# A change to a kernel

A Trainium2 kernel in Tile for eight cores. Each change is traced through the code before it is run; then its result is given, and at the end why.

## The inputs

From the reference program:

~~~python
D_MODEL = 1024
BATCH = 1
SEQ = 1024
DEPTH = 1
MIX_WIDTH = D_MODEL
POOL_WIDTH = MIX_WIDTH // 2
POOL_WINDOWS = (2, 4, 8, 16)
N_POOL_GROUPS = len(POOL_WINDOWS)
POOL_GROUP = POOL_WIDTH // N_POOL_GROUPS
NA_WIDTH = MIX_WIDTH - POOL_WIDTH
NA_HEAD_DIM = 64
NA_HEADS = NA_WIDTH // NA_HEAD_DIM
GRID_W = 64
WIN_ROWS = 8
WIN_COLS = 16
COL_BLOCK = 16
COL_BAND = 2 * WIN_COLS
N_COL_BLOCKS = GRID_W // COL_BLOCK
D_FF = 4 * D_MODEL
IN_WIDTH = POOL_WIDTH + 3 * NA_WIDTH
EPS = 1e-6
kernel_name = "hybrid_pool_neighbourhood_attn_block"
_drawn_inputs = setup_float32
def setup_float32(seed: int = 0) -> dict:
    key = jax.random.key(0)
    ks = jax.random.split(key, 12)
    f32 = jnp.float32
    x = jax.random.normal(ks[0], (BATCH, SEQ, D_MODEL), f32)
    norm_mix_g = 1.0 + 0.02 * jax.random.normal(ks[1], (DEPTH, D_MODEL), f32)
    w_in = jax.random.normal(ks[2], (DEPTH, D_MODEL, IN_WIDTH), f32) * D_MODEL ** -0.5
    w_pool = jax.random.normal(ks[3], (DEPTH, N_POOL_GROUPS, POOL_GROUP, POOL_GROUP), f32) * POOL_GROUP ** -0.5
    pool_scale = 1.0 + 0.1 * jax.random.normal(ks[4], (DEPTH, POOL_WIDTH), f32)
    rpb = 0.5 * jax.random.normal(ks[5], (DEPTH, NA_HEADS, 2 * WIN_ROWS - 1, 2 * WIN_COLS - 1), f32)
    w_out = jax.random.normal(ks[6], (DEPTH, MIX_WIDTH, D_MODEL), f32) * MIX_WIDTH ** -0.5
    norm_mlp_g = 1.0 + 0.02 * jax.random.normal(ks[7], (DEPTH, D_MODEL), f32)
    w_up = jax.random.normal(ks[8], (DEPTH, D_MODEL, D_FF), f32) * D_MODEL ** -0.5
    w_down = jax.random.normal(ks[9], (DEPTH, D_FF, D_MODEL), f32) * D_FF ** -0.5
    final_g = 1.0 + 0.02 * jax.random.normal(ks[10], (D_MODEL,), f32)
    return {"x": x, "norm_mix_g": norm_mix_g, "w_in": w_in, "w_pool": w_pool,
            "pool_scale": pool_scale, "rpb": rpb, "w_out": w_out,
            "norm_mlp_g": norm_mlp_g, "w_up": w_up, "w_down": w_down,
            "final_g": final_g}
def setup_float32(seed=0):
    import zlib
    import numpy as np
    out = dict(_drawn_inputs(seed))
    spreads = {}
    factors = {'norm_mix_g': 4.407, 'norm_mlp_g': 3.445, 'final_g': 2.916}
    for name, (base, spread) in spreads.items():
        noise = np.random.default_rng([zlib.crc32(name.encode()), seed]).standard_normal(out[name].shape)
        drawn = base * np.exp(spread * noise) if base else spread * noise
        out[name] = __import__('jax').numpy.asarray(drawn.astype(out[name].dtype))
    for name, factor in factors.items():
        out[name] = (out[name] * factor).astype(out[name].dtype)
    return out
def setup_inputs():
    return {k: jnp.asarray(v).astype(jnp.bfloat16) for k, v in setup_float32(0).items()}
~~~

## The kernel

This version passes the check below.

~~~python
import numpy as np
import ml_dtypes
import concourse.bass as bass
from concourse import mybir
from concourse.libnrt import PhysicalAddress, get_dma_mask_from_physical, logical_to_physical_core_id
ALL = ("core_a", "core_b", "hbm")
WINDOWS = (2, 4, 8, 16)
NEG = -1e30
EPS = 1e-6
BAND = ((0, 24), (8, 32), (24, 32), (40, 24))
STAGES = ((0, 32), (32, 32), (64, 32), (96, 32))
def input_shard_spec():
    return {"x": (None, ALL, None), "rpb": (None, ALL, None, None),
            "w_up": (None, None, "hbm"), "w_down": (None, "hbm", None)}
def pool_tables():
    T = 1024
    t = np.arange(T)
    tab = np.zeros((4, 128, 5, 128), np.float32)
    for g, w in enumerate(WINDOWS):
        lo = np.clip(t - w // 2, 0, T)
        hi = np.clip(t - w // 2 + w, 0, T)
        s = np.arange(T)[:, None]
        B = ((s >= lo[None]) & (s < hi[None])) / (hi - lo)[None].astype(np.float32)
        B = B - np.eye(T, dtype=np.float32)
        tab[g, :, 0] = B[0:128, 0:128]
        tab[g, :, 1] = B[128:256, 128:256]
        tab[g, :, 2] = B[896:1024, 896:1024]
        tab[g, :, 3] = B[128:256, 256:384]
        tab[g, :, 4] = B[256:384, 128:256]
    return tab.reshape(512, 640).astype(ml_dtypes.bfloat16)
def mask_table():
    t = np.zeros((64, 160), np.float32)
    kr, kc, qc, qr = t[:, 0:16], t[:, 16:80], t[:, 80:144].reshape(64, 4, 16), t[:, 144:160].reshape(64, 2, 8)
    for jb in range(4):
        for c in range(16):
            qc[np.clip(16 * jb + 15 - c - 8, 0, 48), jb, c] = 1
    for hb in range(2):
        for r in range(8):
            qr[49 + np.clip(8 * hb + 7 - r - 4, 0, 8), hb, r] = 1
    for v in range(49):
        kc[v] = np.where((np.arange(64) >= v) & (np.arange(64) < v + 16), 0.0, NEG)
    for w in range(9):
        kr[49 + w] = np.where((np.arange(16) >= w) & (np.arange(16) < w + 8), 0.0, NEG)
    return np.concatenate([kr, kc, qc.reshape(64, 64), qr.reshape(64, 16)], 1).astype(ml_dtypes.bfloat16)
def const_table():
    e = np.eye(128, dtype=np.float32)
    z = np.zeros((128, 64), np.float32)
    c = [e, z]
    for b, w in BAND:
        c += [e.reshape(128, 2, 64)[:, :, b:b + w].reshape(128, 2 * w), z[:, 0:64 - 2 * w], z]
    p = np.arange(128)
    c += [(p[:, None] % m == p[None] % m).astype(np.float32) for m in sorted({m for _, m in STAGES})]
    return np.concatenate(c, 1).astype(ml_dtypes.bfloat16)
def kernel(tc, ins, outs):
    nc = tc.nc
    f32, bf, f32r = mybir.dt.float32, mybir.dt.bfloat16, mybir.dt.float32r
    AF, OP, AX, ET = mybir.ActivationFunctionType, mybir.AluOpType, mybir.AxisListType, mybir.EngineType
    GROUPS = [list(range(8))]
    PE, ACT, DVE, POOL, SP = nc.tensor, nc.scalar, nc.vector, nc.gpsimd, nc.sync
    def after(a, b):
        tc.add_manual_dep(
            a.ins, b.ins.name,
            mybir.DependencyInfo(mybir.DependencyClass.Sync, mybir.DependencyReason.DATA),
            reason="order")
    ctab = nc.inline_tensor(const_table(), name="ctab")
    ptab = nc.inline_tensor(pool_tables(), name="ptab")
    mtab = nc.inline_tensor(mask_table(), name="mtab")
    rpd = nc.dram_tensor("rpd", [24, 64], bf)
    pid = SP.partition_id()
    with tc.sbuf_pool(name="sb", bufs=1) as sb, tc.sbuf_pool(name="wk", bufs=2) as wk, \
            tc.psum_pool(name="ps", bufs=1, reuse_waits="tile") as pp, \
            tc.manual_schedule(engines={ET.PE, ET.Activation, ET.DVE, ET.Pool, ET.SP}):
        def tile(name, shape, dt=bf, tag=None):
            return sb.tile(shape, dt, name=name, tag=tag or name)
        def bank(tag, dt=f32):
            n = {"S": 3, "pt": 2, "ot": 2, "pl": 1}[tag]
            return pp.tile([128, 512 if dt == f32 else 1024], dt, name=f"{tag}b", tag=tag, bufs=n)
        hAt = tile("hAt", [128, 4, 8, 2, 128])
        Zp = tile("Zp", [64, 8, 128])
        Z = tile("Z", [128, 9, 128])
        hP = tile("hP", [128, 8, 128])
        pr = [tile(f"pr{n}", [128, 8 * m], f32) for n, (_, m) in enumerate(STAGES)]
        fa = [tile(f"fa{w}", [128, 4, 1024]) for w in range(2)]
        cm = tc.collective(replica_groups=GROUPS, sems=11 + 2 * len(STAGES),
                           shared_outs=[hAt[:], Zp[:], Z[0:64, 1:9], Z[64:128, 0:8], hP[:], *(t[:] for t in pr), fa[0][:], fa[1][:]])
        cc = cm.__enter__()
        x_sb = tile("x_sb", [128, 1024])
        eps = tile("eps", [128, 1], f32)
        root = tile("root", [128, 1], f32)
        DVE.memset(eps[:], EPS)
        for n in range(2):
            ACT.dma_start(out=x_sb[:, 512 * n:512 * n + 512], in_=ins["x"][0, :, 512 * n:512 * n + 512])
            if n == 0:
                ACT.activation(root[:], eps[:], AF.Sqrt)
        cst = tile("cst", [128, 704 + 128 * len({m for _, m in STAGES})])
        ACT.dma_start(out=cst[:, 0:128], in_=ctab[:, 0:128])
        ident = cst[:, 0:128]
        gv1 = tile("gv1", [8, 128])
        ACT.dma_start(out=gv1[:], in_=ins["norm_mix_g"][0].rearrange("(a p) -> a p", p=128))
        pad = tile("pad", [24, 64])
        qT = tile("qT", [128, 8, 128], f32r, "q4")
        kT = tile("kT", [128, 16, 64], f32r, "k4")
        vb = tile("vb", [128, 4, 4, 66])
        zero = tile("zero", [128, 384])
        DVE.memset(zero[:], 0.0)
        DVE.memset(pad[:], 0.0)
        DVE.memset(vb[:, :, :, 64:66], 1.0)
        gv = tile("gv", [12, 128])
        POOL.dma_start(out=pad[4:19, 16:47], in_=ins["rpb"][0, 0])
        POOL.dma_start(out=gv[0:8, :], in_=ins["norm_mlp_g"][0].rearrange("(a p) -> a p", p=128))
        POOL.dma_start(out=gv[8:12, :], in_=ins["pool_scale"][0].rearrange("(a p) -> a p", p=128))
        win = ins["w_in"][0].rearrange("(a p) f -> p a f", p=128)
        wqk = tile("wqk", [128, 8, 128])
        wvu = tile("wvu", [128, 8, 128])
        SP.dma_start(out=wqk[:, :, 0:64], in_=win[:, :, bass.ds(pid * 64 + 512, 64)])
        SP.dma_start(out=wqk[:, :, 64:128], in_=win[:, :, bass.ds(pid * 64 + 1024, 64)])
        msk = tile("msk", [128, 160])
        SP.dma_start(out=msk[64:128], in_=mtab[:, :])
        SP.dma_start(out=wvu[:, :, 0:64], in_=win[:, :, bass.ds(pid * 64, 64)])
        SP.dma_start(out=wvu[:, :, 64:128], in_=win[:, :, bass.ds(pid * 64 + 1536, 64)])
        ss = tile("ss", [128, 6], f32)
        h = tile("h", [128, 1024])
        hs = tile("hs", [128, 1024])
        for n in range(2):
            lo = 512 * n
            ACT.activation(h[:, lo:lo + 256], x_sb[:, lo:lo + 256], AF.Square, scale=1.0 / 32, accum_out=ss[:, n:n + 1])
            DVE.scalar_tensor_tensor(h[:, lo + 256:lo + 512], x_sb[:, lo + 256:lo + 512], 1.0 / 1024, x_sb[:, lo + 256:lo + 512],
                                     OP.mult, OP.mult, accum_out=ss[:, 2 + n:3 + n])
        DVE.scalar_tensor_tensor(ss[:, 4:5], ss[:, 0:1], EPS, ss[:, 2:3], OP.add, OP.add)
        DVE.tensor_tensor(ss[:, 5:6], ss[:, 4:5], ss[:, 3:4], OP.add)
        ACT.activation(root[:], ss[:, 1:2], AF.Sqrt, bias=ss[:, 5:6])
        rstd = tile("rstd", [128, 1], f32)
        DVE.reciprocal(rstd[:], root[:])
        PIECES = (0, 2, 1, 3)
        for n, i in enumerate(PIECES):
            sl = slice(256 * i, 256 * i + 256)
            if n in (0, 2):
                DVE.tensor_scalar(hs[:, sl], x_sb[:, sl], rstd[:], None, OP.mult)
            else:
                ACT.activation(hs[:, sl], x_sb[:, sl], AF.Copy, scale=rstd[:])
        def dummies(n, tag="pt"):
            warm = bank(tag)
            for _ in range(n):
                PE.matmul(warm[:, 0:384], zero[:, 0:128], zero[:], start=True, stop=True)
        g = tile("g", [128, 12], f32)
        g1 = tile("g1", [128, 8], f32)
        hT = tile("hT", [128, 4, 2, 128])
        dummies(12, "pl")
        gp = bank("pt", bf)
        PE.transpose(gp[:, 0:8], gv1[:], ident[0:8, 0:8])
        DVE.tensor_copy(g1[:], gp[:, 0:8])
        for n, i in enumerate(PIECES):
            hps = bank(("S", "S", "S", "pt")[n], bf)[:, 0:256].rearrange("p (a t) -> p a t", a=2)
            for a in range(2):
                PE.transpose(hps[:, a, :], hs[:, (2 * i + a) * 128:(2 * i + a + 1) * 128], ident)
            for a in range(2):
                if a:
                    ACT.activation(hT[:, i, a], hps[:, a], AF.Copy, scale=g1[:, 2 * i + a:2 * i + a + 1])
                else:
                    DVE.tensor_scalar(hT[:, i, a], hps[:, a], g1[:, 2 * i + a:2 * i + a + 1], None, OP.mult)
        gp = bank("pt", bf)
        PE.transpose(gp[:, 0:12], gv[:], ident[0:12, 0:12])
        dummies(7, "pl")
        DVE.tensor_copy(g[:], gp[:, 0:12])
        ACT.activation(root[:], eps[:], AF.Exp)
        CHUNKS = ((0, 0, 1), (0, 1, 2), (2, 0, 2), (1, 0, 2), (3, 0, 1), (3, 1, 2))
        ag = (*cc.sems[0:5], cc.sems[-1])
        for n, (i, a0, a1) in enumerate(CHUNKS):
            inc = cc.remote_dma_broadcast_einops(hAt[:, i, :, a0:a1], hT[:, i, a0:a1], remote_sem=ag[n],
                                                 repeat="R p a t -> S p R a t")
            if n == 1:
                trig = cc.last_trigger
        for n, (i, a0, a1) in enumerate(CHUNKS):
            cc.wait_inc(ag[n], inc, acquire=[hAt[:, i, :, a0:a1]])
        SP.dma_start(out=rpd[:, :], in_=pad[:])
        mk = msk[64:128]
        DVE.tensor_tensor(kT[64:128], mk[:, 0:16].unsqueeze(2).to_broadcast([64, 16, 64]),
                          mk[:, 16:80].unsqueeze(1).to_broadcast([64, 16, 64]), OP.add)
        for hb in range(2):
            DVE.tensor_tensor(qT[64:128, 4 * hb:4 * hb + 4].rearrange("p j (r c) -> p j r c", r=8),
                              mk[:, 80:144].rearrange("p (j c) -> p j c", j=4).unsqueeze(2).to_broadcast([64, 4, 8, 16]),
                              mk[:, 144 + 8 * hb:152 + 8 * hb].unsqueeze(1).unsqueeze(3).to_broadcast([64, 4, 8, 16]), OP.add)
        U = tile("U", [128, 16, 48])
        for r in range(8):
            d = SP.dma_start(out=U[16 * r:16 * r + 16], in_=bass.AP(tensor=rpd, offset=64 * r, ap=[[1, 16], [64, 16], [1, 48]]))
            if r == 0:
                after(d, trig)
        wout = tile("wout", [128, 8, 1024])
        wup = [tile(f"wup{i}", [128, 8, 512]) for i in range(4)]
        wdn = [tile(f"wdn{i}", [128, 4, 1024]) for i in range(4)]
        sizes = sorted({m for _, m in STAGES})
        gfin = {m: tile(f"gfin{m}", [128, 8 * m]) for m in sizes}
        wo = ins["w_out"][0].rearrange("(a p) f -> p a f", p=128)
        wu = ins["w_up"][0].rearrange("(a p) f -> p a f", p=128)
        wd = ins["w_down"][0].rearrange("(a p) f -> p a f", p=128)
        chunks = [(wout[:, 2 * i:2 * i + 2], wo[:, 2 * i:2 * i + 2]) for i in range(4)]
        for i in range(8):
            hh = i % 2
            chunks.append((wup[i // 2][:, :, 256 * hh:256 * hh + 256], wu[:, :, 256 * i:256 * i + 256]))
        for i in range(8):
            chunks.append((wdn[i // 2][:, 2 * (i % 2):2 * (i % 2) + 2], wd[:, 2 * i:2 * i + 2]))
        for m in sizes:
            for q in range(128 // m):
                chunks.append((gfin[m][m * q:m * q + m], ins["final_g"][8 * m * q:8 * m * q + 8 * m].partition_broadcast(m)))
        chunks = iter(chunks)
        def bulk(n, ev=None):
            for _ in range(n):
                o, s = next(chunks)
                d = SP.dma_start(out=o, in_=s)
                if ev is not None:
                    after(d, ev)
        SP.dma_start(out=cst[:, 128:], in_=ctab[:, 128:])
        bulk(1)
        B = tile("B", [128, 5, 128])
        SP.dma_start(out=B[:], in_=ptab[bass.ds((pid // 2) * 128, 128), :].rearrange("p (s t) -> p s t", s=5))
        bulk(1)
        wpool = tile("wpool", [64, 8, 128])
        SP.dma_start(out=wpool[:], in_=ins["w_pool"][0].rearrange("g (h c) d -> c (g h) d", h=2))
        bulk(2)
        qk = [bank("pt"), bank("pl")]
        vu = [bank("ot"), bank("ot")]
        def do_qk(n):
            i = PIECES[n]
            for b, a in ((0, 0), (1, 0), (0, 1), (1, 1)):
                m = PE.matmul(qk[b][:], wqk[:, 2 * i + a, :], hAt[:, i, 4 * b:4 * b + 4, a, :],
                              start=(n == 0 and a == 0), stop=(n == 3 and a == 1))
        def do_vu(n, parts=(0, 1)):
            i = PIECES[n]
            for a in parts:
                for j in range(8):
                    PE.matmul(vu[j // 4][:, 128 * (j % 4):128 * (j % 4) + 128], hAt[:, i, j, a, :], wvu[:, 2 * i + a, :],
                              start=(n == 0 and a == 0 and j % 4 == 0), stop=(n == 3 and a == 1), skip_group_check=True)
        do_qk(0)
        do_vu(0)
        do_qk(1)
        do_vu(1, (0,))
        do_qk(2)
        do_qk(3)
        do_vu(1, (1,))
        do_vu(2, (0,))
        uv = tile("uv", [128, 8, 128])
        for hb in range(2):
            ACT.copy(kT[0:64, 8 - 8 * hb:16 - 8 * hb], qk[1 - hb][64:128].rearrange("p (r c) -> p r c", r=8))
            DVE.tensor_scalar(qT[0:64, 4 * hb:4 * hb + 4].rearrange("p j (r c) -> p j r c", r=8),
                              qk[hb][0:64].rearrange("p (r j c) -> p j r c", r=8, j=4)[:, :, ::-1, ::-1], 0.125, None, OP.mult)
        OT = tile("OT", [64, 8, 128])
        pT = tile("pT", [64, 8, 128])
        S, P, pt, PT, O, Ob, nm = ({} for _ in range(7))
        obs = [tile(f"ob{i}", [128, 128]) for i in range(2)]
        for o in obs:
            POOL.memset(o[:, 64:128], 0.0)
        def fA(j):
            hb, jb = j // 4, j % 4
            b, w = BAND[jb]
            S[j] = bank("S")[:, 0:12 * w]
            PE.matmul(S[j], qT[:, j, :], kT[:, 4 * hb:4 * hb + 12, b:b + w], start=True, stop=False)
            c0 = (16, 8, 8, 8)[jb]
            m = PE.matmul(S[j], ident, U[:, 4 - 4 * hb:16 - 4 * hb, c0:c0 + w], start=False, stop=True)
            if j == 3:
                bulk(1, m)
        def fM(j):
            nm[j] = wk.tile([128, 1], f32, name="nm", bufs=3)
            DVE.tensor_reduce(nm[j][:], S[j], AX.X, OP.max, negate=True)
        def fE(j):
            P[j] = wk.tile([128, 384], bf, name="P", bufs=3)[:, 0:12 * BAND[j % 4][1]]
            ACT.activation(P[j], S[j], AF.Exp, bias=nm[j][:])
        def fB(j):
            w = 4 * BAND[j % 4][1]
            pt[j] = bank("pt", bf)[0:w, 0:384].rearrange("p (c q) -> p c q", c=3)
            for c in range(3):
                PE.transpose(pt[j][:, c, :], P[j][:, w * c:w * c + w], ident)
        def fBc(j):
            PT[j] = wk.tile([128, 3, 128], bf, name="PT", bufs=2)[0:4 * BAND[j % 4][1]]
            ACT.copy(PT[j], pt[j])
        def fC(j):
            hb, jb = j // 4, j % 4
            O[j] = bank("ot")[:, 0:65]
            for c in range(3):
                PE.matmul(O[j], PT[j][:, c, :], vb[0:4 * BAND[jb][1], jb, hb + c, 0:65], start=(c == 0), stop=(c == 2))
        def fN(j):
            rec = wk.tile([128, 1], f32, name="rec")
            DVE.reciprocal(rec[:], O[j][:, 64:65])
            Ob[j] = obs[j % 2]
            if j % 2 and j < 7:
                ACT.activation(Ob[j][:, 0:64], O[j][:, 0:64], AF.Copy, scale=rec[:])
            else:
                DVE.tensor_scalar(Ob[j][:, 0:64], O[j][:, 0:64], rec[:], None, OP.mult)
        def fD(j):
            hb, jb = j // 4, j % 4
            ot = bank("pl", bf)[:, 0:128]
            PE.transpose(ot, Ob[j][:], ident)
            o = OT[:, 4 * hb:4 * hb + 4].rearrange("p s (r c) -> p (s r) c", r=2)[:, :, 16 * jb:16 * jb + 16]
            DVE.tensor_copy(o, ot[0:64, ::-1].rearrange("p (r c) -> p r c", r=8))
        def pooled(half):
            pl = bank("S")
            for jj in range(4):
                j = 4 * half + jj
                o = pl[:, 128 * jj:128 * jj + 128]
                mid = 0 if j == 0 else (2 if j == 7 else 1)
                PE.matmul(o, uv[:, j, :], B[:, mid, :], start=(jj == 0), stop=False, skip_group_check=True)
                if j > 0:
                    PE.matmul(o[:, 0:16], uv[:, j - 1, :], B[:, 3, 0:16], start=False, stop=(j == 7), skip_group_check=True)
                if j < 7:
                    PE.matmul(o[:, 112:128], uv[:, j + 1, :], B[:, 4, 112:128], start=False, stop=True, skip_group_check=True)
            return pl
        def pooledc(half, pl):
            return ACT.copy(pT[:, 4 * half:4 * half + 4, :].rearrange("p a t -> p (a t)"), pl[0:64, :])
        fA(0)
        fA(1)
        do_vu(2, (1,))
        do_vu(3)
        fA(2)
        fM(0)
        fE(0)
        fM(1)
        fE(1)
        ACT.copy(uv[:, 0:4, :], vu[0][:].rearrange("p (j c) -> p j c", j=4))
        DVE.tensor_copy(uv[:, 4:8, :], vu[1][:].rearrange("p (j c) -> p j c", j=4))
        fM(2)
        fB(0)
        fBc(0)
        fE(2)
        fA(3)
        for b in range(4):
            if b % 2 == 0:
                vps = bank("ot")
            for par in range(2):
                c0 = 192 + 128 * b - 2 * BAND[b][1] * par
                PE.matmul(vps[:, 256 * (b % 2):256 * (b % 2) + 256], cst[:, c0:c0 + 128],
                          uv[:, par::2, 64:128], start=(b % 2 == 0 and par == 0), stop=(par == 1), skip_group_check=True)
            if b % 2 == 1:
                o = vb[:, b - 1:b + 1, :, 0:64].rearrange("p b g c -> p (b g) c")
                (DVE.tensor_copy if b == 1 else ACT.copy)(o, vps[:].rearrange("p (a c) -> p a c", c=64))
        fM(3)
        pl = {0: pooled(0)}
        mixT = tile("mixT", [128, 4, 128])
        xp = []
        def mix():
            mx = bank("pt")
            for gi in range(4):
                for hh in range(2):
                    PE.matmul(mx[:, 128 * gi:128 * gi + 128], wpool[:, 2 * gi + hh, :], Zp[:, 2 * gi + hh, :],
                              start=(gi == 0 and hh == 0), stop=(hh == 1), skip_group_check=True)
            for gi in range(4):
                ACT.activation(mixT[:, gi, :], mx[:, 128 * gi:128 * gi + 128], AF.Copy, scale=g[:, 8 + gi:9 + gi])
        for s in range(1, 10):
            if s < 8:
                fB(s)
            if s + 3 < 8:
                fA(s + 3)
            if s < 8:
                fBc(s)
            if s + 3 < 8:
                fM(s + 3)
            if s + 2 < 8:
                fE(s + 2)
            if s < 9:
                fC(s - 1)
                fN(s - 1)
            if s >= 2:
                fD(s - 2)
            if s == 8:
                mix()
            if s == 2:
                pl[1] = pooled(1)
            if s in (1, 3):
                pc = pooledc(s // 2, pl[s // 2])
            if 4 <= s <= 5:
                dummies(1, "S")
            if s == 6:
                for n in range(2):
                    xp.append(bank("S")[:, 0:256])
                    PE.matmul(xp[n], ident, x_sb[:, 256 * n:256 * n + 256], start=True, stop=False)
            if s == 3:
                inc = cc.remote_dma_broadcast_einops(Zp[:], pT[:], remote_sem=cc.sems[5], rearrange="R p S t -> S p R t")
                bulk(2, pc)
                cc.wait_inc(cc.sems[5], inc, acquire=[Zp[:]])
        for n in range(2, 4):
            xp.append(bank(("S", "ot")[n - 2])[:, 0:256])
            PE.matmul(xp[n], ident, x_sb[:, 256 * n:256 * n + 256], start=True, stop=False)
        ACT.activation(root[:], eps[:], AF.Sqrt)
        inc = cc.remote_dma_broadcast_einops(Z[0:64, 1:9], OT[:], remote_sem=cc.sems[6], rearrange="R p S t -> S p R t")
        inc += cc.remote_dma_broadcast_einops(Z[64:128, 0:8], OT[:], remote_sem=cc.sems[6], rearrange="R p S t -> S p R t")
        trig = cc.last_trigger
        cc.wait_inc(cc.sems[6], inc, acquire=[Z[0:64, 1:9], Z[64:128, 0:8]])
        bulk(5, trig)
        x2 = tile("x2", [128, 1024], f32, "q4")
        x2b = tile("x2b", [128, 1024], bf, "h")
        h2T = tile("h2T", [128, 8, 128])
        for gi in range(4):
            for n in range(4):
                PE.matmul(xp[n], mixT[:, gi, :], wout[:, gi, 256 * n:256 * n + 256], start=False, stop=False)
        def fT(n):
            for a in range(2):
                k = 2 * n + a
                tp = bank("pt", bf)[:, 0:128]
                PE.transpose(tp, x2b[:, 128 * k:128 * k + 128], ident)
                if a == 0:
                    DVE.tensor_scalar(h2T[:, k, :], tp, g[:, k:k + 1], None, OP.mult)
                else:
                    ACT.activation(h2T[:, k, :], tp, AF.Copy, scale=g[:, k:k + 1])
        for n in range(4):
            for i in range(4):
                PE.matmul(xp[n], Z[:, 2 * i + 1, :], wout[:, 4 + i, 256 * n:256 * n + 256], start=False, stop=(i == 3))
            (ACT.copy if n % 2 else DVE.tensor_copy)(x2b[:, 256 * n:256 * n + 256], xp[n])
            if n > 0:
                fT(n - 1)
        up0 = bank("ot")
        def do_up(up, i, kh, src):
            for f in range(4):
                for k in range(4 * kh, 4 * kh + 4):
                    m = PE.matmul(up[:, 128 * f:128 * f + 128], wup[i][:, k, 128 * f:128 * f + 128], src[:, k, :],
                                  start=(k == 0 and f == 0), stop=(k == 7), skip_group_check=True)
            return m
        do_up(up0, 0, 0, h2T)
        fT(3)
        def to_peer(pairs, sem):
            for arm in tc.SwitchCoreId([ET.Pool], n=128):
                me = int(arm) % 128
                pa = PhysicalAddress.from_phys(me ^ 1, node_id=arm.node_id_4)
                for dst, src in pairs:
                    cc.remote_dma(dst, src, remote_sem=sem, pid=pa.pnc, routing_id=pa.rid,
                                  dma_engine_mask=get_dma_mask_from_physical(me, me ^ 1))
            cc.wait_inc(sem, 16 * len(pairs), acquire=[dst for dst, _ in pairs])
        to_peer([(hP[:], h2T[:])], cc.sems[7])
        ss2 = tile("ss2", [128, 4], f32)
        r2 = tile("r2", [128, 1], f32)
        junk = tile("junk", [128, 1024])
        for n in range(4):
            sl = slice(256 * n, 256 * n + 256)
            DVE.tensor_copy(x2[:, sl], xp[n])
        for n in range(2):
            sl = slice(512 * n, 512 * n + 512)
            ACT.activation(junk[:, sl], x2[:, sl], AF.Square, scale=1.0 / 32, accum_out=ss2[:, n:n + 1])
        DVE.scalar_tensor_tensor(r2[:], ss2[:, 0:1], EPS, ss2[:, 1:2], OP.add, OP.add)
        DVE.reciprocal(r2[:], r2[:])
        x2r = tile("x2r", [128, 1024], f32, "k4")
        x2s = []
        for t0, m in STAGES:
            x2s.append(x2r[:, 8 * t0:8 * t0 + 8 * m])
            for q in range(128 // m):
                POOL.tensor_copy(x2s[-1][m * q:m * q + m], x2[t0:t0 + m, 8 * m * q:8 * m * q + 8 * m])
        hid = [tile(f"hid{w}", [128, 16, 128]) for w in range(2)]
        for w in range(2):
            src = (h2T, hP)[w]
            for i in range(4):
                up = up0 if w == i == 0 else bank(("ot", "pt")[i % 2])
                if w or i:
                    do_up(up, i, 0, src)
                m = do_up(up, i, 1, src)
                if w == 0 and i == 0:
                    bulk(8 + sum(128 // q for q in sizes), m)
                hs = hid[w][:, 4 * i:4 * i + 4, :].rearrange("p a t -> p (a t)")
                rl = wk.tile([128, 512], bf, name="rl")
                ACT.activation(rl[:], up[:], AF.Relu)
                DVE.scalar_tensor_tensor(hs, up[:], 0.0, rl[:], OP.max, OP.mult)
        yq = [bank("ot"), bank("ot")]
        part = tile("part", [128, 1024], f32)
        for n in range(2):
            for f in range(16):
                PE.matmul(yq[n][:], hid[1][:, f, :], wdn[f // 4][:, f % 4, 512 * n:512 * n + 512], start=(f == 0), stop=(f == 15))
            lo = 512 * n
            DVE.tensor_copy(part[:, lo:lo + 256], yq[n][:, 0:256])
            ACT.copy(part[:, lo + 256:lo + 512], yq[n][:, 256:512])
            to_peer([(pr[i][m * q:m * q + m], part[t0:t0 + m, 8 * m * q:8 * m * q + 8 * m])
                     for i, (t0, m) in enumerate(STAGES) for q in range(n * 64 // m, (n + 1) * 64 // m)], cc.sems[8 + n])
        junk = tile("junk2", [128, 512])
        msum = {m: tile(f"msum{m}", [128, 128], f32) for m in sizes}
        r2s = tile("r2s", [128, len(STAGES)], f32)
        for i, m in enumerate(sizes):
            ACT.copy(msum[m][:], cst[:, 704 + 128 * i:832 + 128 * i])
        for n, (t0, m) in enumerate(STAGES):
            for q in range(128 // m):
                ACT.copy(r2s[m * q:m * q + m, n:n + 1], r2[t0:t0 + m])
        out = outs[0][0].rearrange("(r p) f -> p r f", p=128)
        xs, x3, xg3, ss3, s3, r3, fin = ([None] * len(STAGES) for _ in range(7))
        def residual(n):
            xs[n] = tile(f"xs{n}", [128, 8 * STAGES[n][1]], f32)
            DVE.scalar_tensor_tensor(xs[n][:], pr[n][:], r2s[:, n:n + 1], x2s[n], OP.mult, OP.add)
        def down(n, c0, c1, hook=None):
            t0, m = STAGES[n]
            y = bank("S")[:, 0:c1 - c0]
            for f in range(16):
                for q in range(128 // m):
                    PE.matmul(y[m * q:m * q + m], hid[0][:, f, t0:t0 + m], wdn[f // 4][:, f % 4, 8 * m * q + c0:8 * m * q + c1],
                              start=(f == 0), stop=(f == 15), skip_group_check=True, tile_position=(0, m * q))
                if hook and f == hook[0]:
                    hook[1]()
            return y
        def sum3(n, y, c0, c1):
            sl = slice(c0, c1)
            DVE.scalar_tensor_tensor(x3[n][:, sl], y, r2s[:, n:n + 1], xs[n][:, sl], OP.mult, OP.add)
        def squares(n, i, c0, c1, dve=False):
            sl = slice(c0, c1)
            if dve:
                DVE.scalar_tensor_tensor(junk[:, sl], x3[n][:, sl], 1.0 / 1024, x3[n][:, sl], OP.mult, OP.mult,
                                         accum_out=ss3[n][:, i:i + 1])
            else:
                ACT.activation(junk[:, sl], x3[n][:, sl], AF.Square, scale=1.0 / 32, accum_out=ss3[n][:, i:i + 1])
        def scale(n):
            m = STAGES[n][1]
            DVE.tensor_tensor(xg3[n][:], x3[n][:], gfin[m][:], OP.mult)
        def total(n, i=0, stop=True):
            if i == 0:
                s3[n] = bank("pl")
            PE.matmul(s3[n][:, 0:1], msum[STAGES[n][1]][:], ss3[n][:, i:i + 1], start=(i == 0), stop=stop)
        def root3(n):
            ACT.activation(ss3[n][:, 3:4], s3[n][:, 0:1], AF.Sqrt, bias=eps[:])
        def recip3(n):
            DVE.reciprocal(r3[n][:], ss3[n][:, 3:4])
        def finish(n):
            m = STAGES[n][1]
            DVE.tensor_scalar(fin[n][:, 0:5 * m], xg3[n][:, 0:5 * m], r3[n][:], None, OP.mult)
            ACT.activation(fin[n][:, 5 * m:], xg3[n][:, 5 * m:], AF.Copy, scale=r3[n][:])
        def gather(n):
            t0, m = STAGES[n]
            sems = cc.sems[10 + 2 * n:12 + 2 * n]
            for arm in tc.SwitchCoreId([ET.Pool], n=512):
                rank = arm.logical % 8
                phys = [logical_to_physical_core_id(arm.logical - rank + r, arm.node_id_4) for r in range(8)]
                mask = [get_dma_mask_from_physical(p, phys[0]) for p in phys]
                w = rank // 4
                pa = PhysicalAddress.from_phys(phys[0], node_id=arm.node_id_4)
                for q in range(128 // m):
                    cc.remote_dma(fa[w][t0:t0 + m, rank % 4, 8 * m * q:8 * m * q + 8 * m], fin[n][m * q:m * q + m], remote_sem=sems[w],
                                  pid=pa.pnc, routing_id=pa.rid, dma_engine_mask=mask[rank])
                if rank == 0:
                    for w in range(2):
                        cc.wait_inc(sems[w], sum(bin(k).count("1") for k in mask[4 * w:4 * w + 4]) * (128 // m), acquire=[fa[w][t0:t0 + m]])
        def stores(n, parts, kinds):
            t0, m = STAGES[n]
            for arm in tc.SwitchCoreId(kinds, n=512):
                if arm.logical % 8 == 0:
                    for e, a, b in parts:
                        e.dma_start(out=out[t0:t0 + m, a:b, :], in_=fa[a // 4][t0:t0 + m, a % 4:(b - 1) % 4 + 1, :])
        last = len(STAGES) - 1
        def send(n):
            finish(n)
            gather(n)
            if n < last:
                stores(n, [(SP, 0, 4), (SP, 4, 8)], [ET.SP])
        residual(0)
        for n, (t0, m) in enumerate(STAGES):
            x3[n] = tile(f"x3{n}", [128, 8 * m], f32)
            xg3[n] = tile(f"xg3{n}", [128, 8 * m], f32)
            ss3[n] = tile(f"ss3{n}", [128, 4], f32)
            r3[n] = tile(f"r3{n}", [128, 1], f32)
            fin[n] = tile(f"fin{n}", [128, 8 * m])
            hook = (15 if n < last else 13, lambda: total(n - 1)) if n else None
            if n < last:
                y = down(n, 0, 8 * m, hook)
                if n:
                    root3(n - 1)
                sum3(n, y, 0, 8 * m)
                if n:
                    recip3(n - 1)
                    send(n - 1)
                squares(n, 0, 0, 8 * m)
                scale(n)
                residual(n + 1)
            else:
                y = down(n, 0, 6 * m, hook)
                root3(n - 1)
                recip3(n - 1)
                sum3(n, y, 0, 6 * m)
                send(n - 1)
                squares(n, 0, 0, 6 * m)
                y = down(n, 6 * m, 8 * m)
                total(n, 0, False)
                sum3(n, y, 6 * m, 8 * m)
                squares(n, 1, 6 * m, 8 * m, True)
                total(n, 1)
                scale(n)
                root3(n)
                recip3(n)
                send(n)
        cm.__exit__(None, None, None)
        stores(last, [(SP, 0, 4), (ACT, 4, 8)], [ET.SP, ET.Activation])
~~~

## The check

Each version is built for the chip and then run in the instruction-level simulator with its race detector on. The run must end, and the outputs must be finite and agree with the reference within bounds. A version can fail by a data race, a semaphore race, a deadlock, NaN or inf, wrong values, a read of memory that it has not written, or a refusal by the build. The simulator fills memory that was never written with NaN and refuses most reads of bytes that still belong to an earlier tile. Tile gives a tile its slot at its first write; tiles of one tag take their slots in the order in which the code first writes them, while other ready work may be reordered; a deadlock over slots is found when the kernel is built.

## Change 1, to the kernel above

~~~diff
--- before.py
+++ after.py
@@ -76,7 +76,7 @@
             n = {"S": 3, "pt": 2, "ot": 2, "pl": 1}[tag]
             return pp.tile([128, 512 if dt == f32 else 1024], dt, name=f"{tag}b", tag=tag, bufs=n)
         hAt = tile("hAt", [128, 4, 8, 2, 128])
-        Zp = tile("Zp", [64, 8, 128])
+        Zp = tile("Zp", [128, 8, 64])
         Z = tile("Z", [128, 9, 128])
         hP = tile("hP", [128, 8, 128])
         pr = [tile(f"pr{n}", [128, 8 * m], f32) for n, (_, m) in enumerate(STAGES)]
@@ -210,13 +210,12 @@
                 if ev is not None:
                     after(d, ev)
         SP.dma_start(out=cst[:, 128:], in_=ctab[:, 128:])
-        bulk(1)
         B = tile("B", [128, 5, 128])
         SP.dma_start(out=B[:], in_=ptab[bass.ds((pid // 2) * 128, 128), :].rearrange("p (s t) -> p s t", s=5))
-        bulk(1)
-        wpool = tile("wpool", [64, 8, 128])
-        SP.dma_start(out=wpool[:], in_=ins["w_pool"][0].rearrange("g (h c) d -> c (g h) d", h=2))
-        bulk(2)
+        wpool = tile("wpool", [128, 8, 128])
+        for e in range(2):
+            SP.dma_start(out=wpool[64 * e:64 * e + 64], in_=ins["w_pool"][0].rearrange("g (h c) d -> c (g h) d", h=2))
+        bulk(3)
         qk = [bank("pt"), bank("pl")]
         vu = [bank("ot"), bank("ot")]
         def do_qk(n):
@@ -244,7 +243,7 @@
             DVE.tensor_scalar(qT[0:64, 4 * hb:4 * hb + 4].rearrange("p j (r c) -> p j r c", r=8),
                               qk[hb][0:64].rearrange("p (r j c) -> p j r c", r=8, j=4)[:, :, ::-1, ::-1], 0.125, None, OP.mult)
         OT = tile("OT", [64, 8, 128])
-        pT = tile("pT", [64, 8, 128])
+        pT = tile("pT", [128, 8, 64])
         S, P, pt, PT, O, Ob, nm = ({} for _ in range(7))
         obs = [tile(f"ob{i}", [128, 128]) for i in range(2)]
         for o in obs:
@@ -255,9 +254,7 @@
             S[j] = bank("S")[:, 0:12 * w]
             PE.matmul(S[j], qT[:, j, :], kT[:, 4 * hb:4 * hb + 12, b:b + w], start=True, stop=False)
             c0 = (16, 8, 8, 8)[jb]
-            m = PE.matmul(S[j], ident, U[:, 4 - 4 * hb:16 - 4 * hb, c0:c0 + w], start=False, stop=True)
-            if j == 3:
-                bulk(1, m)
+            PE.matmul(S[j], ident, U[:, 4 - 4 * hb:16 - 4 * hb, c0:c0 + w], start=False, stop=True)
         def fM(j):
             nm[j] = wk.tile([128, 1], f32, name="nm", bufs=3)
             DVE.tensor_reduce(nm[j][:], S[j], AX.X, OP.max, negate=True)
@@ -291,20 +288,20 @@
             PE.transpose(ot, Ob[j][:], ident)
             o = OT[:, 4 * hb:4 * hb + 4].rearrange("p s (r c) -> p (s r) c", r=2)[:, :, 16 * jb:16 * jb + 16]
             DVE.tensor_copy(o, ot[0:64, ::-1].rearrange("p (r c) -> p r c", r=8))
-        def pooled(half):
+        def pooled():
             pl = bank("S")
-            for jj in range(4):
-                j = 4 * half + jj
-                o = pl[:, 128 * jj:128 * jj + 128]
+            for j in range(8):
                 mid = 0 if j == 0 else (2 if j == 7 else 1)
-                PE.matmul(o, uv[:, j, :], B[:, mid, :], start=(jj == 0), stop=False, skip_group_check=True)
-                if j > 0:
-                    PE.matmul(o[:, 0:16], uv[:, j - 1, :], B[:, 3, 0:16], start=False, stop=(j == 7), skip_group_check=True)
-                if j < 7:
-                    PE.matmul(o[:, 112:128], uv[:, j + 1, :], B[:, 4, 112:128], start=False, stop=True, skip_group_check=True)
+                for e in range(2):
+                    o = pl[64 * e:64 * e + 64, 64 * j:64 * j + 64]
+                    pos = dict(skip_group_check=True, tile_position=(0, 64 * e))
+                    nb, src, cols = ((j - 1, 3, slice(0, 16)), (j + 1, 4, slice(48, 64)))[e]
+                    edge = 0 <= nb < 8
+                    PE.matmul(o, uv[:, j, 0:64], B[:, mid, 64 * e:64 * e + 64], start=(j == 0), stop=not edge, **pos)
+                    if edge:
+                        PE.matmul(o[:, cols], uv[:, nb, 0:64], B[:, src, 64 * e + cols.start:64 * e + cols.stop],
+                                  start=False, stop=True, **pos)
             return pl
-        def pooledc(half, pl):
-            return ACT.copy(pT[:, 4 * half:4 * half + 4, :].rearrange("p a t -> p (a t)"), pl[0:64, :])
         fA(0)
         fA(1)
         do_vu(2, (1,))
@@ -332,15 +329,17 @@
                 o = vb[:, b - 1:b + 1, :, 0:64].rearrange("p b g c -> p (b g) c")
                 (DVE.tensor_copy if b == 1 else ACT.copy)(o, vps[:].rearrange("p (a c) -> p a c", c=64))
         fM(3)
-        pl = {0: pooled(0)}
+        pl = pooled()
         mixT = tile("mixT", [128, 4, 128])
         xp = []
         def mix():
             mx = bank("pt")
             for gi in range(4):
                 for hh in range(2):
-                    PE.matmul(mx[:, 128 * gi:128 * gi + 128], wpool[:, 2 * gi + hh, :], Zp[:, 2 * gi + hh, :],
-                              start=(gi == 0 and hh == 0), stop=(hh == 1), skip_group_check=True)
+                    for e in range(2):
+                        PE.matmul(mx[:, 128 * gi + 64 * e:128 * gi + 64 * e + 64], wpool[64 * e:64 * e + 64, 2 * gi + hh, :],
+                                  Zp[64 * e:64 * e + 64, 2 * gi + hh, :], start=(gi == hh == e == 0), stop=(hh == 1),
+                                  skip_group_check=True)
             for gi in range(4):
                 ACT.activation(mixT[:, gi, :], mx[:, 128 * gi:128 * gi + 128], AF.Copy, scale=g[:, 8 + gi:9 + gi])
         for s in range(1, 10):
@@ -354,27 +353,24 @@
                 fM(s + 3)
             if s + 2 < 8:
                 fE(s + 2)
+            if s == 8:
+                mix()
             if s < 9:
                 fC(s - 1)
                 fN(s - 1)
             if s >= 2:
                 fD(s - 2)
-            if s == 8:
-                mix()
-            if s == 2:
-                pl[1] = pooled(1)
-            if s in (1, 3):
-                pc = pooledc(s // 2, pl[s // 2])
+            if s == 1:
+                pc = ACT.copy(pT[:].rearrange("p a t -> p (a t)"), pl[:])
+                inc = cc.remote_dma_broadcast_einops(Zp[:], pT[:], remote_sem=cc.sems[5], rearrange="R p S t -> S p R t")
+                bulk(4, pc)
+                cc.wait_inc(cc.sems[5], inc, acquire=[Zp[:]])
             if 4 <= s <= 5:
                 dummies(1, "S")
             if s == 6:
                 for n in range(2):
                     xp.append(bank("S")[:, 0:256])
                     PE.matmul(xp[n], ident, x_sb[:, 256 * n:256 * n + 256], start=True, stop=False)
-            if s == 3:
-                inc = cc.remote_dma_broadcast_einops(Zp[:], pT[:], remote_sem=cc.sems[5], rearrange="R p S t -> S p R t")
-                bulk(2, pc)
-                cc.wait_inc(cc.sems[5], inc, acquire=[Zp[:]])
         for n in range(2, 4):
             xp.append(bank(("S", "ot")[n - 2])[:, 0:256])
             PE.matmul(xp[n], ident, x_sb[:, 256 * n:256 * n + 256], start=True, stop=False)
~~~

### Trace

1. Hunks, in order.
 - `Zp` becomes [128, 8, 64].
 - Before the projections, `wpool` becomes [128, 8, 128] and is loaded twice; the `bulk` calls become `bulk(3)`.
 - `pT` becomes [128, 8, 64].
 - `fA` drops its `bulk(1, m)` at j == 3.
 - `pooled` fills one "S" bank with two 64-column tiles; `pooledc` goes.
 - `mix` splits into halves e at partitions 0 and 64, all in the one "pt" bank `mx`.
 - In the loop, `mix()` moves ahead of `fC(7)`. The single copy, the send on `cc.sems[5]` and `bulk(4, pc)` move to s == 1.

2. Bytes and chunks. `Zp` and `pT` each fall from 2048 to 1024 bytes per partition, and `wpool` stays at 2048. Old `bulk` calls up to the attention send were 1+1+2+1+2+5 = 12; new ones are 3+4+5 = 12. The later `bulk(8 + ...)` therefore meets the same chunks. The fourth `wout` chunk now comes after `pc`, and its reader, the `wout[:, gi, ...]` matmul with gi = 3, comes after the loop. The counts agree.

3. Does `pooled` compute the same averages?
 - For j=0, e=0: nb = -1, so one matmul with start and stop.
 - For j=0, e=1: nb = 1, src = 4, and B columns are 64+48 to 64+64, that is 112:128, into columns 48:64 of the half.
 - For j=3, e=0: nb = 2, src = 3, columns 0:16.
 - For j=7, e=1: nb = 8, no edge.
 
 These are the old edge terms, divided by half.

4. Do the two starts in bank `pl` clear each other? e=0 writes partitions 0-63 and e=1 writes 64-127, with M = 64. The Trainium skill's PSUM page says that `first_mm` clears the bank only over the quadrants written. The e=1 start clears quadrants 2 and 3 alone, and later j values find clear bits and overwrite. The column tiles both have K = 128 (row position 0); that page lets different column tiles write one bank at once. `tile_position=(0, 64 * e)` matches the output start. This closes.

5. Layout through the send. Column 64*j+t of `pl` goes to `pT[64e+c, j, t]`. The pattern "R p S t -> S p R t" puts it in `Zp[64e+c, R, t]` on core j. `wpool` has the same (g h) block in both halves, so `wpool[64 * e:64 * e + 64, 2 * gi + hh, :]` meets the right channel rows. Both loads write all 128 partitions before any read. `cc.wait_inc(cc.sems[5], inc, acquire=[Zp[:]])` uses the increment returned by that send. Nothing is unwritten.

6. "S" slots, three of them. Order: S0, S1, S2, S3, pl, S4, S5, S6, S7, two dummies, xp0, xp1, xp2.
 - S4 follows S2's release by `fE(2)`, which is earlier.
 - S5 takes S3's slot, free after `fE(3)` at s = 1.
 - S6 at s = 3 takes pl's slot, free after the copy at s = 1.
 - S7 at s = 4 takes S4's, released by `fE(4)` at s = 2.
 - The dummies follow `fE(5)` and `fE(6)`; xp0, xp1 and xp2 come later in the code than the dummies and `fE(7)` at s = 5.
 
 No cycle appears.

7. Can the moved `mix()` hang? At s = 8 PE waits on `Zp`, whose senders need only the s = 1 copies on all cores. Those copies do not depend on `fC(7)`. The "pt" slot for `mx` was last held by the tile of `fB(6)`, drained by `fBc(6)`. Bulk loads waiting on `pc` hold SP back, but nothing that leads to `pc` sits behind them. There is no circular wait.

8. Arithmetic flags in `mix`. `start=(gi == hh == e == 0)` is true only at the first matmul, which writes M = 128 and so clears the whole bank. At gi=0, hh=0, e=1, columns 64:128 have clear bits and are overwritten. At hh = 1 both halves add. At gi = 3 the ranges are 384:448 and 448:512, inside the bank. Executed one at a time, the sums are right.

9. Are those matmuls executed one at a time? With e=0 the operands start at partition 0, K = 64; with e=1, `wpool[64:128]` and `Zp[64:128]` start at partition 64, K = 64. These are different row tiles, (0, 0) and (64, 0). Each writes all 128 partitions of the same bank `mx`, in alternating order: e=0, e=1, e=0, e=1, sixteen matmuls. The PSUM page says that different row tiles may not access one bank at the same time, that the ISA cannot restrict it, and that software must synchronise them. Disjoint columns do not help: the measured collision is per bank and quadrant. At 64 fp32 columns per matmul it is far beyond the four columns at which the error was seen.

10. Does any line order the pair? They sit back to back on PE; no `after(...)`, semaphore or different engine comes between. The tensor-engine page describes tiles in different row groups starting about 4 ns apart. MATMULs finish in program order, yet they overlap while streaming, so queue order does not separate the writes. Tile gives two PE instructions queue order only, which falls short across row tiles. The old `mix` had all operands at partitions 0-63, one row tile, so the hazard is new.

11. Remaining places. `down` still uses column tiles only. Dropping `bulk(1, m)` removes just a pacing wait on a weight load. Its destination `wup` tile is not shared, so no protection is lost.

12. Weighing. Layout, counts, slots and waits hold. The single fault found is in `mix`: row tiles 0 and 64 write one PSUM bank with nothing between them, on every schedule, since they are adjacent on PE. The forecast is a PSUM bank conflict reported as a race; the doubt is whether the detector models row-tile overlap.

Verdict before the run: it fails with a data race (chance of passing: 33 in 100).

### Result

The version failed with a data race.

~~~text
concourse.bass_interp.WorkerRaceCondition: Worker process crashed during simulation: 1 (exit code 1), 2 (exit code 1), 3 (exit code 1), 7 (exit code 1)
Worker 1 raised bass_rust.PsumBankConflict: PSUM bank conflict (core 0): PE WRITE(ptb_589) and the earlier PE WRITE(ptb_589) both use PSUM bank 2, partitions 0-31, and nothing orders them: the earlier instruction is PE instruction #430 and engine PE is only synchronized with PE instructions through #410. PSUM collision: two Tensor Engine matmuls from different row tiles (stationary operands at SBUF partitions 0 and 64, tiling mode 64x128) write the same PSUM bank quadrant (partitions 0-127 and 0-127) without ordering. The PE array runs different row tiles of one tiling mode concurrently; on tr [cut]
Prior Instruction I-590 :  PE Matmult wait:S[DMAHOSTGEN3_88]>=32 out=[dt.float32@ptb_589_set:[[512, 128], [1, 64]]] in=[dt.bfloat16@Zp_108_set:[[512, 64], [1, 64]], dt.bfloat16@wpool_256_set:[[1024, 64], [1, 128]]] start_tensor_calc=True stop_tensor_calc=False tile_size=(64, 128) tile_position=(0, 0) ldweights=False  layer=timed_kernel
Current Instruction I-591 :  PE Matmult out=[dt.float32@ptb_589_set+64:[[512, 128], [1, 64]]] in=[dt.bfloat16@Zp_108_set+32768:[[512, 64], [1, 64]], dt.bfloat16@wpool_256_set+65536:[[1024, 64], [1, 128]]] start_tensor_calc=False stop_tensor_calc=False tile_size=(64, 128) tile_position=(64, 0) ldweights=False  layer=timed_kernel
Prior Instruction Traceback:
File "kernel.py", line 357, in kernel
mix()
File "kernel.py", line 340, in mix
PE.matmul(mx[:, 128 * gi + 64 * e:128 * gi + 64 * e + 64], wpool[64 * e:64 * e + 64, 2 * gi + hh, :],
~~~

## Trying a fix

Steps 9 and 10 found it: `ptb_589` is `mx`, I-590 is the e=0 matmul at (0, 0), I-591 the e=1 matmul at (64, 0), and PE is synchronized only through #410. A repair needs a separate bank per row tile.

~~~diff
--- before.py
+++ after.py
@@ -334,13 +334,15 @@
         xp = []
         def mix():
-            mx = bank("pt")
+            mx = [bank("pt"), bank("pt")]
             for gi in range(4):
                 for hh in range(2):
                     for e in range(2):
-                        PE.matmul(mx[:, 128 * gi + 64 * e:128 * gi + 64 * e + 64], wpool[64 * e:64 * e + 64, 2 * gi + hh, :],
-                                  Zp[64 * e:64 * e + 64, 2 * gi + hh, :], start=(gi == hh == e == 0), stop=(hh == 1),
+                        PE.matmul(mx[e][:, 64 * gi:64 * gi + 64], wpool[64 * e:64 * e + 64, 2 * gi + hh, :],
+                                  Zp[64 * e:64 * e + 64, 2 * gi + hh, :], start=(gi == hh == 0), stop=(hh == 1),
                                   skip_group_check=True)
             for gi in range(4):
-                ACT.activation(mixT[:, gi, :], mx[:, 128 * gi:128 * gi + 128], AF.Copy, scale=g[:, 8 + gi:9 + gi])
+                for e in range(2):
+                    ACT.activation(mixT[:, gi, 64 * e:64 * e + 64], mx[e][:, 64 * gi:64 * gi + 64], AF.Copy,
+                                   scale=g[:, 8 + gi:9 + gi])
         for s in range(1, 10):
             if s < 8:
~~~

Each "pt" bank now takes matmuls from one row tile only, and its own first matmul clears it. The two slots come from `fB(6)` and `fB(7)`, both drained by `fBc` before s = 8, and `fT(0)` waits only for the ACT copies. Eight copies fill all of `mixT`. No extra bank is needed. The remaining risk is a fault in the moved send that the first stop hid; it seems small. Chance of passing: 87 in 100.

The patched version passed the check.

The run confirms that the patch cures the fault in the simulator: each bank takes writes from a single row tile, so no order is needed, and it was not run on a chip. The patch keeps the split halves and their possible overlap; it gives up one shared "pt" bank for two and four copies for eight. "`fT(0)` waits only for the ACT copies" is false: its transposes also need `x2b[:, 0:256]`. "A repair needs a separate bank per row tile" is too strong: an order between the two row tiles' writes to one bank would also do.

## Why change 1 failed

The Trainium skill's PSUM page gives the deciding rule: different row tiles may not access one bank at the same time, and software must order them. Before the change `wpool` and `Zp` lay on partitions 0-63 only, so `mix()` used one row tile.

A run on a chip would go wrong too: that page records error 1004 for such writes at four or more fp32 columns, and here there are 64.

The trace in hindsight. Steps 9 and 10 decided it.

Step 2 has a false statement: the fourth `wout` chunk's "reader, the `wout[:, gi, ...]` matmul with gi = 3". Chunk i covers `wout[:, 2 * i:2 * i + 2]`, so the fourth covers indices 6 and 7, read by `wout[:, 4 + i, ...]` with i = 2 and 3; gi = 3 reads the second chunk. Those readers also come after the loop, so its conclusion stands.

The doubt in step 12, whether the detector models row-tile overlap, is settled: it does. The patched version also bears out that layout, counts, slots and waits held.

To carry over. When a change puts the operands of some matmuls on other partitions, check the start partition of each matmul's operands. Matmuls from different row tiles of one tiling mode that write the same quadrant of one PSUM bank need ordering or separate banks, even at disjoint columns.
